# A change to a kernel

A Trainium2 kernel in Tile for eight cores. Each change is traced through the code before it is run; then its result is given, and at the end why.

## The inputs

From the reference program:

~~~python
D_MODEL = 2048
BATCH = 1
SEQ = 256
DEPTH = 2
HEAD_DIM = 128
D_MIX = D_MODEL
N_HEADS_A = 10
N_HEADS_B = 6
N_HEADS_C = 8
N_HEADS_D = 8
IDX_HEADS = 16
IDX_DIM = 64
TOPK_MAX = 256
DILATED = ((128, 1), (512, 4), (2048, 16))
BLOCK = 128
ROPE_THETA = 10000.0
EPS = 1e-6
A_Q = N_HEADS_A * HEAD_DIM
IDX_Q = IDX_HEADS * IDX_DIM
B_W = N_HEADS_B * HEAD_DIM
C_W = N_HEADS_C * HEAD_DIM
D_W = N_HEADS_D * HEAD_DIM
SPLIT0 = (A_Q, HEAD_DIM, HEAD_DIM, IDX_Q, IDX_DIM, IDX_HEADS, B_W, B_W, B_W, D_MIX)
SPLIT1 = (C_W, C_W, C_W, D_W, D_W, D_W, N_HEADS_D, D_MIX)
IN0 = sum(SPLIT0)
IN1 = sum(SPLIT1)
kernel_name = 'hybrid_dsa_dilated_stickbreak_fox'
F32 = jnp.float32
_drawn_inputs = setup_float32
def setup_float32(seed: int = 0) -> dict:
    key = jax.random.key(0)
    ks = jax.random.split(key, 10)
    nrm = jax.random.normal
    return {
        'x': nrm(ks[0], (BATCH, SEQ, D_MODEL), F32),
        'norm0': 1.0 + 0.02 * nrm(ks[1], (D_MODEL,), F32),
        'w_in0': nrm(ks[2], (D_MODEL, IN0), F32) * D_MODEL ** -0.5,
        'w_out0': nrm(ks[3], (D_MIX, D_MODEL), F32) * D_MIX ** -0.5,
        'norm1': 1.0 + 0.02 * nrm(ks[4], (D_MODEL,), F32),
        'w_in1': nrm(ks[5], (D_MODEL, IN1), F32) * D_MODEL ** -0.5,
        'b_f1': 2.0 + 0.5 * nrm(ks[6], (N_HEADS_D,), F32),
        'w_out1': nrm(ks[7], (D_MIX, D_MODEL), F32) * D_MIX ** -0.5,
        'norm_f': 1.0 + 0.02 * nrm(ks[8], (D_MODEL,), F32),
    }
def setup_float32(seed=0):
    import zlib
    import numpy as np
    out = dict(_drawn_inputs(seed))
    spreads = {}
    factors = {'norm0': 3.924, 'norm1': 5.709, 'norm_f': 2.864}
    for name, (base, spread) in spreads.items():
        noise = np.random.default_rng([zlib.crc32(name.encode()), seed]).standard_normal(out[name].shape)
        drawn = base * np.exp(spread * noise) if base else spread * noise
        out[name] = __import__('jax').numpy.asarray(drawn.astype(out[name].dtype))
    for name, factor in factors.items():
        out[name] = (out[name] * factor).astype(out[name].dtype)
    return out
def setup_inputs():
    return {k: jnp.asarray(v).astype(jnp.bfloat16) for k, v in setup_float32(0).items()}
~~~

## The kernel

This version passes the check below. Parts that the changes do not touch are left out, as marked.

~~~python
import numpy as np
from contextlib import ExitStack
import ml_dtypes
import concourse.bass as bass
from concourse import mybir
BF = mybir.dt.bfloat16
F32 = mybir.dt.float32
F16 = mybir.dt.float16
AF = mybir.ActivationFunctionType
OP = mybir.AluOpType
AX = mybir.AxisListType
GROUPS = [list(range(8))]
S = 256
D = 2048
SC = 128 ** -0.5
# ... lines 16 to 18 left out
P = 128
def input_shard_spec():
    return {}
def _rope_tab(half):
    p = np.arange(P)
    inv = 10000.0 ** (-(np.arange(half, dtype=np.float64)) / half)
    ang = np.arange(S, dtype=np.float64)[None, :] * inv[p % half][:, None]
    sign = np.where((p % (2 * half)) < half, -1.0, 1.0)[:, None]
    return np.cos(ang).astype(np.float32), (np.sin(ang) * sign).astype(np.float32)
def _tables():
    bf = ml_dtypes.bfloat16
    c128, s128 = _rope_tab(64)
    rope = np.stack([c128, s128], axis=1)
    inv = 10000.0 ** (-(np.arange(32, dtype=np.float64)) / 32)
    ang = np.arange(S, dtype=np.float64)[:, None] * inv[None, :]
    cs, sn = np.cos(ang), np.sin(ang)
    idx = np.concatenate([cs, -sn, sn], 1).reshape(2, P, 96).transpose(1, 0, 2).reshape(P, 192)
    q = np.arange(S)[:, None]
    k = np.arange(S)[None, :]
    dist = q - k
    cnt = ((dist >= 0) & (dist <= 128)).astype(int)
    for dil in (4, 16):
        cnt = cnt + ((dist >= 0) & (dist % dil == 0) & (dist // dil <= 128)).astype(int)
    biasb = np.where(cnt > 0, np.log(np.maximum(cnt, 1)), NEG).astype(np.float32)
# ... lines 43 to 48 stand in the diff
    for c in range(8):
        for b in range(2):
            cm[c, b * 16:(b + 1) * 16] = causal[b * P + 16 * c: b * P + 16 * c + 16]
        full = (causal if c < 5 else biasb).reshape(2, P, S).transpose(1, 0, 2)
        bias[c] = full / BETA
        sel[c, :, 2 * c] = 1.0
        sel[c, :, 16 + 2 * c + 1] = 1.0
        sel[c, :, 32] = 1.0 if c < 5 else 0.0
        sel[c, :, 33] = 0.0 if c < 5 else 1.0
        sel[c, :, 34] = 1.0 if c < 4 else 0.0
# ... lines 59 to 63 left out
    sumsel = np.zeros((P, 2, 32), np.float32)
    for b in range(2):
        for r in range(8):
            for i in range(16):
                sumsel[r * 16 + i, b, b * 16 + i] = 1.0
    nl = np.where(pp >= ff, -1.0, 0.0)
    nu = np.stack([np.where(b * P + pp <= k, -1.0, 0.0) for b in range(2)], 1)
    mkey = np.where(pp < ff, 0.0, NEG)
    mq = np.where(pp >= ff, 0.0, NEG)
    late = np.concatenate([nl, nu.reshape(P, 512), mkey, mq], 1)
# ... lines 74 to 80 stand in the diff
    nc = tc.nc
    tab = {n: nc.inline_tensor(a, name=n + "_tab") for n, a in _tables().items()}
    def after(inst, dep):
        tc.add_manual_dep(inst.ins, dep.ins.name,
                          mybir.DependencyInfo(mybir.DependencyClass.Sync, mybir.DependencyReason.DATA), reason="dma order")
# ... lines 86 to 91 stand in the diff
        pool = st.enter_context(tc.sbuf_pool(name="s", bufs=1))
        tp = st.enter_context(tc.sbuf_pool(name="t", bufs=2))
        pm = st.enter_context(tc.psum_pool(name="pm", bufs=4))
        pa = st.enter_context(tc.psum_pool(name="pa", bufs=2))
        pz_ = st.enter_context(tc.psum_pool(name="pz", bufs=2))
        dma = nc.sync.dma_start
        def ps(shape=(P, 512), dt=F32):
            return pm.tile(list(shape), dt, name="ps", tag="ps")
        def psa(shape, dt=F32):
            return pa.tile(list(shape), dt, name="psa", tag="psa")
        def psz(shape):
            return pz_.tile(list(shape), F32, name="psz", tag="psz")
        def sb(shape, dt, name, tag=None):
# ... lines 105 to 117 stand in the diff
            nsem[0] += 1
            inc = cc.remote_dma_broadcast_einops(dst, src, remote_sem=s, sizes=sizes, **pat)
            cc.wait_inc(s, inc, acquire=[dst])
        AG = "R p f -> S p R f"
        st.enter_context(tc.manual_schedule())
        xs = sb((P, 2, D), BF, "xs", "W0")
        xv = x.rearrange("(b p) d -> p b d", p=P)
        identb = sb((P, P), BF, "identb")
        gr = sb((16, P), BF, "gr")
        w0v = ins["w_in0"].rearrange("(k p) n -> p k n", p=P)
        w1v = ins["w_in1"].rearrange("(k p) n -> p k n", p=P)
        w_ix = sb((P, 16, 208), BF, "w_ix")
        H = D // 2
        def xload(i):
            dma(out=xs[:, :, i * 512:i * 512 + 512], in_=xv[:, :, i * 512:i * 512 + 512])
        def wload(i):
            ks = slice(i * 4, i * 4 + 4)
# ... lines 135 to 137 left out
        dma(out=identb[:], in_=tab["ident"][:, :])
        dma(out=gr[:], in_=ins["norm0"].rearrange("(k p) -> k p", p=P))
# ... lines 140 to 146 left out
        sel = sb((P, 64), F32, "sel")
        idxt = sb((P, 192), F32, "idxt")
        dma(out=idxt[:], in_=tab["idx"][:, :])
        dma(out=sel[:], in_=tab["sel"][bass.ds(pid, 1), :, :].rearrange("a p f -> (a p) f"))
        sel_iw = sel[:, 0:32].rearrange("p (a h) -> p a h", a=2)
        fA, fB, fC, fD = (sel[:, 32 + i:33 + i] for i in range(4))
        sel_f = sel[:, 40:56].rearrange("p (a h) -> p a h", a=2)
# ... lines 154 to 173 stand in the diff
        def warm(n):
            for _ in range(n):
                nc.tensor.matmul(pw[:], wz[:, 0:128], wz[:], start=True, stop=True)
        warm(6)
        ones = sb((P, 1), BF, "ones")
        nc.gpsimd.memset(ones[:], 1.0)
        epst = sb((P, 1), F32, "epst")
        nc.gpsimd.memset(epst[:], EPS)
        nones = sb((P, P), F16, "nones")
# ... lines 183 to 187 left out
        nc.gpsimd.tensor_copy(ident, identb[:])
        identh = sb((P, P), F16, "identh")
        def rstd(ss, nm, bias):
            r = sb((P, 1), F32, nm)
            nc.scalar.activation(r[:], ss, AF.Ln, scale=1.0 / D, bias=bias)
            nc.scalar.activation(r[:], r[:], AF.Exp, scale=-0.5)
            return r
        def rstd_newton(ss, nm, n):
            v, r, t, r2 = (sb((P, n), F32, nm + c) for c in "vrtw")
# ... lines 197 to 206 stand in the diff
        g0 = sb((P, 16), F32, "g0")
        sq4 = sb((P, 4), F32, "sq4")
        junk = sb((P, 2, H), BF, "junk")
        pgt = psa((P, 16), BF)
        def xchunk(k0, n):
            pt = ps((P, n, 256), BF)
            for k in range(k0, k0 + n):
                for b in range(2):
                    nc.tensor.transpose(pt[:, k - k0, b * P:(b + 1) * P], xs[:, b, k * P:(k + 1) * P], identb[:])
            if k0 == 0:
                nc.tensor.transpose(pgt[:], gr[:], identb[0:16, 0:16])
                nc.vector.tensor_copy(g0[:], pgt[:])
            for k in range(k0, k0 + n):
                nc.scalar.activation(ht[:, k, :], pt[:, k - k0, :], AF.Copy, scale=g0[:, k:k + 1])
# ... lines 221 to 234 stand in the diff
        def ix_range(k0, k1, bs=(0, 1)):
            for k in range(k0, k1):
# ... lines 237 to 242 stand in the diff
        xchunk(6, 2)
        ix_range(2, 4)
        xchunk(8, 2)
        xchunk(10, 2)
        ix_range(4, 6)
        xchunk(12, 2)
# ... lines 249 to 255 stand in the diff
        ix_range(11, 16, (1,))
        iqk = sb((P, 2, 2, P), F32, "iqk")
        iw = sb((P, 2, 2), F32, "iw")
        def idx_rope(b):
            v4 = pix[b][:, 0:192].rearrange("p (h a i) -> p h a i", h=3, a=2)
            m1 = tp.tile([P, 3, 2, 32], F32, name="m1")
            m2 = tp.tile([P, 3, 2, 32], F32, name="m2")
            it = tp.tile([P, 192], F32, name="it")
            cb = idxt[:, 96 * b:96 * b + 32].unsqueeze(1).unsqueeze(1).to_broadcast([P, 3, 2, 32])
            nc.vector.tensor_tensor(out=m1[:], in0=v4, in1=cb, op=OP.mult)
# ... lines 266 to 270 left out
        def idx_w(b):
            wsel = tp.tile([P, 2, 16], F32, name="wsel")
            nc.vector.tensor_tensor(out=wsel[:], in0=pix[b][:, 192:208].unsqueeze(1).to_broadcast([P, 2, 16]), in1=sel_iw, op=OP.mult)
            nc.vector.tensor_reduce(out=iw[:, b, :], in_=wsel[:], op=OP.add, axis=AX.X)
        def idx_transpose(b, it):
            p = ps((P, 2, P))
            nc.tensor.transpose(p[:, 0, :], it[:, 0:128], ident)
            for h in range(2):
                nc.tensor.transpose(p[64 * h:64 * h + 64, 1, :], it[:, 128:192], ident)
            nc.scalar.copy(iqk[:, b], p[:])
        def idx_dots(b):
            nk = P * (b + 1)
            pd = [ps((P, b + 1, P)) for _ in range(2)]
            for h in range(2):
                hs = slice(64 * h, 64 * h + 64)
                nc.tensor.matmul(pd[h][:], iqk[hs, b, 0, :], iqk[hs, 0:b + 1, 1, :], start=True, stop=True)
            f = [q[:].rearrange("p a k -> p (a k)") for q in pd]
            t0 = tp.tile([P, S], F32, name="t0")
            t1 = tp.tile([P, S], F32, name="t1")
            nc.scalar.activation(t1[:, 0:nk], f[1], AF.Relu)
            nc.vector.tensor_scalar(out=t0[:, 0:nk], in0=f[0], scalar1=0.0, scalar2=iw[:, b, 0:1], op0=OP.max, op1=OP.mult)
            return nc.vector.scalar_tensor_tensor(out=sc[:, b, 0:nk], in0=t1[:, 0:nk], scalar=iw[:, b, 1:2], in1=t0[:, 0:nk],
                                                  op0=OP.mult, op1=OP.add)
        def bcast(r, b0, n, dst):
            p = ps((P, n * P))
            for b in range(n):
# ... lines 297 to 367 stand in the diff
            nc.vector.max(out=m8[:], in_=swk[cur][:])
            nc.vector.match_replace(out=swk[1 - cur][:], in_to_replace=m8[:], in_values=swk[cur][:], imm_value=-3.0e38)
# ... lines 370 to 419 stand in the diff
        def silu_act(ge_):
            g, e = ge_
            nc.scalar.activation(e[:], e[:], AF.Exp, scale=-1.0)
            nc.scalar.activation(e[:], e[:], AF.Ln, bias=1.0)
            nc.scalar.activation(e[:], e[:], AF.Exp, scale=-1.0)
# ... lines 425 to 527 stand in the diff
        g1 = sb((P, 2), F32, "g1")
        nc.vector.tensor_copy(g1[:], gb1[:])
        x1 = [sb((P, 2, P), F16, "x1%d" % b) for b in range(2)]
        msgs = [sb((P, 2, P), F16, "msg%d" % b) for b in range(2)]
        sends, sqs = [], []
        def oproj0(b):
            sq = tp.tile([P, 2, P], BF, name="sq")
            po = [ps((P, P)) for _ in range(2)]
            for j in range(2):
# ... lines 537 to 543 left out
                s_ = nc.vector.tensor_scalar(out=msgs[b][:, j, :], in0=po[j][:], scalar1=g1[:, j:j + 1], scalar2=None, op0=OP.mult)
                nc.scalar.square(sq[:, j, :], po[j][:])
                nc.scalar.copy(x1[b][:, j, :], po[j][:])
            sends.append(s_)
            exchange(ev1[b][:], msgs[b][:].rearrange("p j s -> p (j s)"), repeat=AG)
            sqs.append(sq)
        def sumsq(b):
            pss = ps((P, 1))
            for j in range(2):
                nc.tensor.matmul(pss[:], sqs[b][:, j, :], ones[:], start=j == 0, stop=j == 1)
            mss = sb((P, 1), F32, "mss%d" % b)
            fin = nc.vector.tensor_copy(mss[:], pss[:])
# ... lines 556 to 566 stand in the diff
        lfh = sb((P, 2, 2), F16, "lfh")
        rbc1 = sb((P, S), F32, "rbc1")
        y1 = [sb((P, 2, P), F16, "y1%d" % b) for b in range(2)]
        BS = [slice(0, P), slice(P, S)]
        RB = [rbc1[:, BS[b]].unsqueeze(1).to_broadcast([P, 2, P]) for b in range(2)]
        r1 = [None, None]
        def ch(b, k):
            return ev1[b][:, k // 2, (k % 2) * P:(k % 2 + 1) * P]
        def proj(w, b, p=None, hs=(0, 1)):
            p = p or psa((P, 2, P))
# ... lines 577 to 588 left out
        def fproj1(b):
            p = ps((P, 8))
            for k in range(16):
                nc.tensor.matmul(p[:], ch(b, k), w_f[:, k, :], start=k == 0, stop=k == 15)
            return p
# ... lines 594 to 604 left out
        def forget_in(b, p):
            fl = tp.tile([P, 8], F32, name="fl")
            la = tp.tile([P, 8], F32, name="la")
            nc.vector.scalar_tensor_tensor(out=fl[:], in0=p[:], scalar=r1[b][:], in1=bff[:], op0=OP.mult, op1=OP.add)
            nc.scalar.activation(la[:], fl[:], AF.Abs)
            nc.scalar.activation(la[:], la[:], AF.Exp, scale=-1.0)
            nc.scalar.activation(la[:], la[:], AF.Ln, bias=1.0)
            return fl, la
        def forget_out(b, fl, la):
            lt = tp.tile([P, 2, 8], F32, name="lt")
            lf = tp.tile([P, 2], F32, name="lf")
            nc.vector.scalar_tensor_tensor(out=la[:], in0=fl[:], scalar=0.0, in1=la[:], op0=OP.min, op1=OP.subtract)
            nc.vector.tensor_tensor(out=lt[:], in0=la[:].unsqueeze(1).to_broadcast([P, 2, 8]), in1=sel_f, op=OP.mult)
            nc.vector.tensor_reduce(out=lf[:], in_=lt[:], op=OP.add, axis=AX.X)
            nc.vector.tensor_copy(lfh[:, b, :], lf[:])
# ... lines 620 to 637 left out
        def forget_z(b):
            nk = P * (b + 1)
            pz = ps((P, 2, nk))
# ... lines 641 to 649 left out
        def soft1(b, pz):
            nk = P * (b + 1)
            mx = tp.tile([P, 2], F32, name="mx1")
            sm = tp.tile([P, 2], F32, name="sm1")
            pr = tp.tile([P, 2, S], F16, name="pr1", tag="A")
# ... lines 655 to 673 left out
        def out1_res(b):
            po = [ps((P, P)) for _ in range(2)]
# ... lines 676 to 693 left out
        def finish(b, r2):
            for hf in range(2):
                hs = slice(hf * H, (hf + 1) * H)
                for j in range(2):
# ... lines 698 to 700 left out
                    if eng is nc.scalar:
                        nc.scalar.activation(o, i, AF.Copy, scale=r2[:])
                    else:
                        eng.tensor_scalar(out=o, in0=i, scalar1=r2[:], scalar2=None, op0=OP.mult)
                dma(out=outs[0][0, b * P:(b + 1) * P, hs], in_=ob[:, b, hs])
        gps = [None, None]
        gs = [None, None]
        def gate1(b, h, k0=0, k1=16):
            if h == 0 and k0 == 0:
                gps[b] = psa((P, 2, P))
# ... lines 711 to 717 stand in the diff
            exchange(ev2[b][h][:], y1[b][:, h, :], repeat=AG)
        pq0 = psa((P, 2, P))
        proj(w_q1, 0, pq0, (0,))
# ... lines 721 to 749 stand in the diff
        wc0 = stick_w(0, pd0)
        kmul(1, pk1)
        gate1(0, 0, 0, 8)
        pc1, pd1 = stick(1)
        gate1(0, 0, 8, 12)
# ... lines 755 to 759 left out
        pr0, sm0 = soft1(0, pz0)
        pr1, sm1 = soft1(1, pz1)
        sp1 = soft_plus_max(1, pc1, ez1)
        dg0 = diag(sm0, fD)
        suffix(1, pd1, sp1)
        wc1 = stick_w(1, pd1)
        dg1 = diag(sm1, fD)
        silu1(0)
        pt0 = ptrans(0, pr0, dg0)
# ... lines 769 to 771 left out
        pt1 = ptrans(1, pr1, dg1)
# ... lines 773 to 781 left out
        for h in range(2):
            po = ps((P, P))
# ... lines 784 to 788 left out
        for h in range(2):
            po = ps((P, P))
# ... lines 791 to 811 left out
~~~

## The check

Each version is built for the chip and then run in the instruction-level simulator with its race detector on. The run must end, and the outputs must be finite and agree with the reference within bounds. A version can fail by a data race, a semaphore race, a deadlock, NaN or inf, wrong values, a read of memory that it has not written, or a refusal by the build. The simulator fills memory that was never written with NaN and refuses most reads of bytes that still belong to an earlier tile. Tile gives a tile its slot at its first write; tiles of one tag take their slots in the order in which the code first writes them, while other ready work may be reordered; a deadlock over slots is found when the kernel is built.

## Change 1, to the kernel above

~~~diff
--- before.py
+++ after.py
@@ -43,6 +43,15 @@
     causal = np.where(dist >= 0, 0.0, NEG).astype(np.float32)
     pp = np.arange(P)[:, None]
     ff = np.arange(P)[None, :]
+    half = np.arange(64, dtype=np.float64)
+    ang = np.arange(S, dtype=np.float64)[:, None] * (10000.0 ** (-half / 64))[None, :]
+    rot = np.stack([np.cos(ang), np.cos(ang), -np.sin(ang), np.sin(ang)], 1) * SC ** 0.5
+    plain = np.stack([np.ones_like(ang), np.ones_like(ang), 0 * ang, 0 * ang], 1)
+    kvt = np.zeros((8, P, 2, 2, 4, 64), np.float16)
+    for c in range(8):
+        kind = (rot, rot) if c < 3 else (plain, plain) if c < 6 else (rot, plain)
+        for i in range(2):
+            kvt[c, :, :, i] = kind[i].reshape(2, P, 4, 64).transpose(1, 0, 2, 3)
     cm = np.zeros((8, 32, S), np.float32)
     sel = np.zeros((8, P, 64), np.float32)
     bias = np.zeros((8, P, 2, S), np.float32)
@@ -74,7 +83,7 @@
     out = {
         "ident": ident.astype(bf), "idx": idx.astype(np.float32), "rope": (rope * SC ** 0.5).astype(np.float32),
         "sumsel": sumsel.reshape(P, 64).astype(np.float32), "late": late.astype(bf),
-        "sel": sel, "cm": cm, "bias": bias.reshape(8, P, 2 * S).astype(bf),
+        "sel": sel, "cm": cm.astype(bf), "kvt": kvt.reshape(8, P, 1024), "bias": bias.reshape(8, P, 2 * S).astype(bf),
     }
     return {n: np.ascontiguousarray(a) for n, a in out.items()}
 def kernel(tc, ins, outs):
@@ -86,6 +95,7 @@
     pid = nc.sync.partition_id()
     isb = ((pid + 3) >> 3) & 1
     isd = (pid >> 2) & 1
+    iskv = 1 - (((pid + 2) >> 3) & 1)
     x = ins["x"][0]
     nc.scalar.preload_act_table_set("natural_log_exp_and_others")
     with ExitStack() as st:
@@ -105,13 +115,14 @@
             return pool.tile(list(shape), dt, name=name, tag=tag or name)
         scr = sb((P, 2, S), F32, "scr")
         mska = sb((P, 2, S), BF, "mska")
+        evkv = sb((P, 8, 512), F16, "evkv")
         ev0 = [[sb((P, 8, P), F16, "ev0%d%d" % (b, h)) for h in range(2)] for b in range(2)]
         ev1 = [sb((P, 8, 256), F16, "ev1%d" % b) for b in range(2)]
         es1 = [sb((P, 8, 1), F32, "es1%d" % b) for b in range(2)]
         ev2 = [[sb((P, 8, P), F16, "ev2%d%d" % (b, h)) for h in range(2)] for b in range(2)]
         ev3 = [[sb((P, 8, 65), F32, "ev3%d%d" % (b, j)) for j in range(2)] for b in range(2)]
-        shared = [scr, mska] + ev0[0] + ev0[1] + ev1 + es1 + ev2[0] + ev2[1] + ev3[0] + ev3[1]
-        cc = st.enter_context(tc.collective(replica_groups=GROUPS, shared_outs=[t[:] for t in shared], sems=18))
+        shared = [scr, mska, evkv] + ev0[0] + ev0[1] + ev1 + es1 + ev2[0] + ev2[1] + ev3[0] + ev3[1]
+        cc = st.enter_context(tc.collective(replica_groups=GROUPS, shared_outs=[t[:] for t in shared], sems=19))
         nsem = [0]
         def exchange(dst, src, sizes=None, **pat):
             s = cc.sems[nsem[0]]
@@ -154,20 +165,16 @@
         def slab(name, src, off, tag=None):
             t = sb((P, 16, 256), BF, name, tag)
             return t, dma(out=t[:], in_=src[:, :, bass.ds(off, 256)])
-        w_q, _ = slab("w_q", w0v, pid * 256 + isb * 1360, "W1")
-        rope = sb((P, 2, S), F32, "rope")
-        dma(out=rope[:], in_=tab["rope"][:, :, :])
+        w_kv, _ = slab("w_kv", w0v, iskv * (pid * 256 + 2128) + 1280, "W2")
+        kvt_t = sb((P, 1024), F16, "kvt")
+        dma(out=kvt_t[:], in_=tab["kvt"][bass.ds(pid, 1), :, :].rearrange("a p f -> (a p) f"))
+        kvt = kvt_t[:].rearrange("p (b h c i) -> p b h c i", b=2, h=2, c=4)
         sumsel_t = sb((P, 64), F32, "sumsel")
         dma(out=sumsel_t[:], in_=tab["sumsel"][:, :])
         sumsel = sumsel_t[:].rearrange("p (b i) -> p b i", b=2)
-        cm = sb((32, S), F32, "cm")
+        cm = sb((32, S), BF, "cm")
         dma(out=cm[:], in_=tab["cm"][bass.ds(pid, 1), :, :].rearrange("a p f -> (a p) f"))
-        w_k, _ = slab("w_k", w0v, isb * (pid * 256 + 848) + 1280, "W2")
-        xsl = sb((P, 2, 256), BF, "xsl")
-        dma(out=xsl[:], in_=xv[:, :, bass.ds(pid * 256, 256)])
-        bias_t = sb((P, 2 * S), BF, "bias")
-        dma(out=bias_t[:], in_=tab["bias"][bass.ds(pid, 1), :, :].rearrange("a p f -> (a p) f"))
-        bias = bias_t[:].rearrange("p (b n) -> p b n", b=2)
+        w_q, _ = slab("w_q", w0v, pid * 256 + isb * 1360, "W1")
         wz = sb((P, 512), BF, "wz")
         nc.vector.memset(wz[:], 0.0)
         pw = psa((P, 512))
@@ -197,10 +204,10 @@
             nc.gpsimd.tensor_scalar(out=v[:], in0=ss, scalar1=1.0 / D, scalar2=EPS, op0=OP.mult, op1=OP.add)
             nc.scalar.activation(r[:], v[:], AF.Ln)
             nc.scalar.activation(r[:], r[:], AF.Exp, scale=-0.5)
-            nc.vector.tensor_tensor(out=t[:], in0=r[:], in1=r[:], op=OP.mult)
-            nc.vector.tensor_tensor(out=t[:], in0=t[:], in1=v[:], op=OP.mult)
-            nc.vector.tensor_scalar(out=t[:], in0=t[:], scalar1=-0.5, scalar2=1.5, op0=OP.mult, op1=OP.add)
-            nc.vector.tensor_tensor(out=r2[:], in0=t[:], in1=r[:], op=OP.mult)
+            nc.gpsimd.tensor_tensor(out=t[:], in0=r[:], in1=r[:], op=OP.mult)
+            nc.gpsimd.tensor_tensor(out=t[:], in0=t[:], in1=v[:], op=OP.mult)
+            nc.gpsimd.tensor_scalar(out=t[:], in0=t[:], scalar1=-0.5, scalar2=1.5, op0=OP.mult, op1=OP.add)
+            nc.gpsimd.tensor_tensor(out=r2[:], in0=t[:], in1=r[:], op=OP.mult)
             return r2
         ht = sb((P, 16, S), F16, "ht", "W5")
         lo = sb((P, 16, S), BF, "lo", "W3")
@@ -221,14 +228,18 @@
             for k in range(k0, k0 + n):
                 nc.vector.scalar_tensor_tensor(out=lo[:, k, :], in0=pt[:, k - k0, :], scalar=g0[:, k:k + 1], in1=ht[:, k, :],
                                                op0=OP.mult, op1=OP.subtract)
+        junkp = sb((P, H), F32, "junkp")
         def square(i, eng):
             hf, b = i // 2, i % 2
             v = xs[:, b, hf * H:(hf + 1) * H]
             if eng is nc.scalar:
-                nc.scalar.activation(junk[:, 0, :], v, AF.Square, accum_out=sq4[:, i:i + 1])
+                nc.scalar.activation(junk[:, b, :], v, AF.Square, accum_out=sq4[:, i:i + 1])
             else:
-                nc.vector.tensor_tensor_reduce(out=junk[:, 1, :], in0=v, in1=v, scale=1.0, scalar=0.0, op0=OP.mult, op1=OP.add,
-                                               accum_out=sq4[:, i:i + 1])
+                nc.gpsimd.tensor_tensor(out=junkp[:], in0=v, in1=v, op=OP.mult)
+                n = H // 2
+                while n >= 64:
+                    nc.gpsimd.tensor_tensor(out=junkp[:, 0:n], in0=junkp[:, 0:n], in1=junkp[:, n:2 * n], op=OP.add)
+                    n //= 2
         pix = [psz((P, 208)) for _ in range(2)]
         def ix_mm(k, b, hi):
             nc.tensor.matmul(pix[b][:], hi[:, k, b * P:(b + 1) * P], w_ix[:, k, :], start=(k == 0 and hi is ht), stop=(k == 15 and hi is lo))
@@ -237,6 +248,7 @@
                 for hi in (ht, lo):
                     for b in bs:
                         ix_mm(k, b, hi)
+        square(0, nc.gpsimd)
         for k0, n in ((0, 1), (1, 1), (2, 2), (4, 2)):
             xchunk(k0, n)
         ix_range(0, 2)
@@ -249,7 +261,7 @@
         ix_range(6, 8)
         xchunk(14, 2)
         nc.gpsimd.tensor_copy(identh[:], ident)
-        for i in range(3):
+        for i in range(1, 4):
             square(i, nc.scalar)
         ix_range(8, 11)
         ix_range(11, 16, (0,))
@@ -297,71 +309,70 @@
                 nc.tensor.matmul(p[:, b * P:(b + 1) * P], r[:, b0 + b:b0 + b + 1].to_broadcast([P, P]), ident, start=True, stop=True)
             nc.scalar.copy(dst, p[:])
         rbc = sb((P, S), F32, "rbc")
-        pq = [psa((P, S)) for _ in range(2)]
-        def fproj(p, w, h, ks):
-            for k in ks:
-                nc.tensor.matmul(p[h][:], w[:, k, h * P:(h + 1) * P], ht[:, k, :], start=k == 0, stop=k == 15)
-        def qproj(h, ks):
-            fproj(pq, w_q, h, ks)
+        pkv = [psa((P, S)) for _ in range(2)]
+        def kvproj(b, k0, k1):
+            for k in range(k0, k1):
+                nc.tensor.matmul(pkv[b][:], ht[:, k, b * P:(b + 1) * P], w_kv[:, k, :], start=k == 0, stop=k == 15)
         it0 = idx_rope(0)
-        idx_w(0)
+        nc.vector.tensor_reduce(out=sq4[:, 0:1], in_=junkp[:, 0:64], op=OP.add, axis=AX.X)
         idx_transpose(0, it0)
         it1 = idx_rope(1)
+        idx_w(0)
         idx_w(1)
-        qproj(0, range(4))
-        idx_dots(0)
-        idx_transpose(1, it1)
-        square(3, nc.scalar)
         ss0 = sb((P, 2), F32, "ss0")
         nc.gpsimd.tensor_tensor(out=ss0[:], in0=sq4[:, 0:2], in1=sq4[:, 2:4], op=OP.add)
-        qproj(0, range(4, 7))
+        kvproj(0, 0, 4)
+        idx_transpose(1, it1)
+        idx_dots(0)
+        r0 = rstd_newton(ss0[:], "r0", 2)
+        kvproj(0, 4, 6)
         last_score = idx_dots(1)
-        r0 = rstd_newton(ss0[:], "r0", 2)
         exchange(scr[:], sc[:], rearrange="R (S p) b n -> S (R p) b n", sizes={"p": 16})
+        kvproj(0, 6, 16)
+        bcast(r0, 0, 2, rbc[:])
+        psum_s = ps((32, S))
+        nc.tensor.matmul(psum_s[:], identb[0:32, 0:32], cm[:], start=True, stop=False)
+        kvproj(1, 0, 6)
+        nc.tensor.matmul(psum_s[:], sumsel[:, 1, :], scr[:, 1, :], start=False, stop=False)
+        nc.tensor.matmul(psum_s[:, 0:P], sumsel[:, 0, :], scr[:, 0, 0:P], start=False, stop=True)
+        kvproj(1, 6, 16)
+        rope = sb((P, 2, S), F32, "rope")
+        d_ = dma(out=rope[:], in_=tab["rope"][:, :, :])
+        after(d_, last_score)
+        w_g, _ = slab("w_g", w0v, pid * 256 + 4944)
+        xsl = sb((P, 2, 256), BF, "xsl")
+        dma(out=xsl[:], in_=xv[:, :, bass.ds(pid * 256, 256)])
+        bias_t = sb((P, 2 * S), BF, "bias")
+        dma(out=bias_t[:], in_=tab["bias"][bass.ds(pid, 1), :, :].rearrange("a p f -> (a p) f"))
+        bias = bias_t[:].rearrange("p (b n) -> p b n", b=2)
+        kvm = sb((P, 2, 2, P), F16, "kvm")
+        v0 = pkv[0][:].rearrange("p (h a i) -> p h a i", h=2, a=2)
+        kv1 = sb((P, 2, 2, 64), F32, "kv1")
+        kv2 = sb((P, 2, 2, 64), F32, "kv2")
+        cs = [kvt[:, b, :, 0:2, :].rearrange("p h a i -> p h (a i)") for b in range(2)]
+        nc.vector.scalar_tensor_tensor(out=kv1[:].rearrange("p h a i -> p h (a i)"), in0=pkv[0][:].rearrange("p (h n) -> p h n", h=2), scalar=r0[:, 0:1], in1=cs[0], op0=OP.mult, op1=OP.mult)
+        for a in range(2):
+            nc.vector.scalar_tensor_tensor(out=kv2[:, :, a, :], in0=v0[:, :, 1 - a, :], scalar=r0[:, 0:1], in1=kvt[:, 0, :, 2 + a, :],
+                                           op0=OP.mult, op1=OP.mult)
+        nc.vector.tensor_tensor(out=kvm[:, :, 0, :], in0=kv1[:].rearrange("p h a i -> p h (a i)"),
+                                in1=kv2[:].rearrange("p h a i -> p h (a i)"), op=OP.add)
+        v1_ = pkv[1][:].rearrange("p (h a i) -> p h a i", h=2, a=2)
+        kv3 = sb((P, 2, 2, 64), F32, "kv3")
+        kv4 = sb((P, 2, 2, 64), F32, "kv4")
+        nc.scalar.activation(kv3[:], v1_, AF.Copy, scale=r0[:, 1:2])
+        for a in range(2):
+            nc.scalar.activation(kv4[:, :, a, :], v1_[:, :, 1 - a, :], AF.Copy, scale=r0[:, 1:2])
         identA = sb((P, P), BF, "identA")
         identB = sb((P, P), F16, "identB")
+        nc.vector.tensor_scalar(out=identA[:], in0=identb[:], scalar1=fA, scalar2=None, op0=OP.mult)
+        nc.gpsimd.tensor_tensor(out=kv3[:].rearrange("p h a i -> p h (a i)"), in0=kv3[:].rearrange("p h a i -> p h (a i)"), in1=cs[1], op=OP.mult)
+        nc.gpsimd.tensor_tensor(out=kv4[:].rearrange("p h a i -> p h (a i)"), in0=kv4[:].rearrange("p h a i -> p h (a i)"), in1=kvt[:, 1, :, 2:4, :].rearrange("p h a i -> p h (a i)"), op=OP.mult)
+        last_kv = nc.gpsimd.tensor_tensor(out=kvm[:, :, 1, :], in0=kv3[:].rearrange("p h a i -> p h (a i)"),
+                                          in1=kv4[:].rearrange("p h a i -> p h (a i)"), op=OP.add)
+        exchange(evkv[:], kvm[:].rearrange("p h b n -> p (h b n)"), repeat=AG)
         nc.gpsimd.tensor_scalar(out=identB[:], in0=identb[:], scalar1=BETA, scalar2=None, op0=OP.mult)
-        rA = sb((P, 2), F32, "rA")
-        rB = sb((P, 2), F32, "rB")
-        nc.vector.tensor_scalar(out=identA[:], in0=identb[:], scalar1=fA, scalar2=None, op0=OP.mult)
-        nc.vector.tensor_scalar(out=rA[:], in0=r0[:], scalar1=fA, scalar2=None, op0=OP.mult)
-        nc.vector.tensor_scalar(out=rB[:], in0=r0[:], scalar1=fB, scalar2=None, op0=OP.mult)
-        qproj(0, range(7, 16))
-        psum_s = ps((32, S))
-        qproj(1, range(0, 2))
-        bcast(r0, 0, 2, rbc[:])
-        pzs = []
-        for b in range(2):
-            nk = P * (b + 1)
-            pz = psz((P, 2, nk))
-            nc.tensor.matmul(pz[:], identB[:], bias[:, b, 0:nk].unsqueeze(1).to_broadcast([P, 2, nk]), start=True, stop=False)
-            pzs.append(pz)
-        nc.tensor.matmul(psum_s[:], sumsel[:, 1, :], scr[:, 1, :], start=True, stop=False)
-        nc.tensor.matmul(psum_s[:, 0:P], sumsel[:, 0, :], scr[:, 0, 0:P], start=False, stop=True)
-        qproj(1, range(2, 16))
-        for i in range(2):
-            nc.vector.tensor_tensor(out=rope[:, i, :], in0=rope[:, i, :], in1=rbc[:], op=OP.mult)
-        w_v, d_ = slab("w_v", w0v, isb * (pid * 256 + 1616) + 1280, "W4")
-        after(d_, last_score)
-        w_g, _ = slab("w_g", w0v, pid * 256 + 4944)
-        w_o0, _ = slab("w_o0", ins["w_out0"].rearrange("(k p) n -> p k n", p=P), pid * 256)
-        w_f = sb((P, 16, 8), BF, "w_f")
-        dma(out=w_f[:], in_=w1v[:, :, 6144:6152])
-        def rope_half(out, src, last):
-            sw = tp.tile([P, S], F32, name="sw")
-            t1 = tp.tile([P, S], F32, name="rt1")
-            nc.scalar.copy(sw[0:64], src[64:128])
-            nc.scalar.copy(sw[64:128], src[0:64])
-            nc.scalar.copy(t1[:], src[:])
-            nc.gpsimd.tensor_tensor(out=sw[:], in0=sw[:], in1=rope[:, 1, :], op=OP.mult)
-            nc.gpsimd.tensor_tensor(out=t1[:], in0=t1[:], in1=rope[:, 0, :], op=OP.mult)
-            return lambda: last.tensor_tensor(out=out, in0=t1[:], in1=sw[:], op=OP.add)
-        qT = sb((P, 2, S), F16, "qT")
-        kr = [sb((P, S), F16, "kr%d" % h) for h in range(2)]
-        rope_half(qT[:, 0, :], pq[0], nc.gpsimd)()
         swk = [sb((32, S), F32, "swk%d" % i) for i in range(2)]
-        nc.vector.tensor_tensor(out=swk[1][:], in0=psum_s[:], in1=rbc[0:32, :], op=OP.mult)
-        nc.vector.tensor_tensor(out=swk[0][:], in0=swk[1][:], in1=cm[:], op=OP.add)
+        nc.vector.tensor_tensor(out=swk[0][:], in0=psum_s[:], in1=rbc[0:32, :], op=OP.mult)
         cur = 0
         for rnd in range(8):
             m8 = tp.tile([32, 8], F32, name="m8")
@@ -370,50 +381,130 @@
             cur = 1 - cur
         mrow = sb((32, S), BF, "mrow")
         last_mask = nc.vector.tensor_scalar(out=mrow[:], in0=swk[cur][:], scalar1=-2.0e38, scalar2=NEG, op0=OP.is_gt, op1=OP.mult)
-        rope_half(qT[:, 1, :], pq[1], nc.gpsimd)()
-        pk = [psa((P, S)) for _ in range(2)]
-        fproj(pk, w_k, 0, range(16))
-        fproj(pk, w_k, 1, range(16))
-        rope_half(kr[0][:], pk[0], nc.gpsimd)()
-        last = rope_half(kr[1][:], pk[1], nc.vector)
+        def fproj(w, h):
+            p = psa((P, S))
+            for k in range(16):
+                nc.tensor.matmul(p[:], w[:, k, h * P:(h + 1) * P], ht[:, k, :], start=k == 0, stop=k == 15)
+            return p
+        for i in range(2):
+            nc.gpsimd.tensor_tensor(out=rope[:, i, :], in0=rope[:, i, :], in1=rbc[:], op=OP.mult)
+        def rope_half(out, src):
+            sw = tp.tile([P, S], F32, name="sw")
+            t1 = tp.tile([P, S], F32, name="rt1")
+            nc.scalar.copy(sw[0:64], src[64:128])
+            nc.scalar.copy(sw[64:128], src[0:64])
+            nc.scalar.copy(t1[:], src[:])
+            nc.gpsimd.tensor_tensor(out=sw[:], in0=sw[:], in1=rope[:, 1, :], op=OP.mult)
+            nc.gpsimd.tensor_tensor(out=t1[:], in0=t1[:], in1=rope[:, 0, :], op=OP.mult)
+            nc.gpsimd.tensor_tensor(out=out, in0=t1[:], in1=sw[:], op=OP.add)
+        qT = sb((P, 2, S), F16, "qT")
+        for h in range(2):
+            rope_half(qT[:, h, :], fproj(w_q, h))
+        pzs = []
+        for b in range(2):
+            nk = P * (b + 1)
+            pz = psz((P, 2, nk))
+            nc.tensor.matmul(pz[:], identB[:], bias[:, b, 0:nk].unsqueeze(1).to_broadcast([P, 2, nk]), start=True, stop=False)
+            pzs.append(pz)
+        b40 = sb((P, 1), F32, "b40")
+        nc.gpsimd.memset(b40[:], 40.0)
+        gte = [[sb((P, S), F32, "gt%d%d" % (h, i)) for i in range(2)] for h in range(2)]
+        pg0 = fproj(w_g, 0)
+        nc.scalar.copy(gte[0][0][:], pg0[:])
+        nc.gpsimd.tensor_tensor(out=gte[0][0][:], in0=gte[0][0][:], in1=rbc[:], op=OP.mult)
+        nc.scalar.activation(gte[0][1][:], gte[0][0][:], AF.Relu, bias=b40[:])
+        nc.scalar.activation(gte[0][1][:], gte[0][1][:], AF.Exp, scale=-1.0, bias=b40[:])
+        nc.scalar.activation(gte[0][1][:], gte[0][1][:], AF.Ln, bias=1.0)
+        nc.scalar.activation(gte[0][1][:], gte[0][1][:], AF.Exp, scale=-1.0)
+        nc.gpsimd.tensor_tensor(out=gte[0][1][:], in0=gte[0][0][:], in1=gte[0][1][:], op=OP.mult)
+        pg1 = fproj(w_g, 1)
+        kt = sb((P, 2, S), F16, "kt")
+        vt = sb((P, 2, S), F16, "vt")
+        units = evkv[:].rearrange("p r (u n) -> p (r u) n", u=2)
+        isa = 1 - isb
+        pb = (pid + 3) & 3
+        for h in range(2):
+            dma(out=kt[:, h:h + 1, :], in_=units[:, bass.ds((isa * 12 + isb * (pb * 2 + h)) & 15, 1), :])
+        for h in range(2):
+            dma(out=vt[:, h:h + 1, :], in_=units[:, bass.ds((isa * 13 + isb * (pb * 2 + 6 + h)) & 15, 1), :])
+        kr = [sb((P, S), F16, "kr%d" % h) for h in range(2)]
+        for h in range(2):
+            pt = ps((P, S), F16)
+            for b in range(2):
+                nc.tensor.transpose(pt[:, b * P:(b + 1) * P], kt[:, h, b * P:(b + 1) * P], identh[:])
+            nc.scalar.copy(kr[h][:], pt[:])
         exchange(mska[:], mrow[:], repeat="R (b p) n -> S (R p) b n", sizes={"b": 2, "p": 16})
-        last()
-        q2 = sb((P, 2, S), F16, "q2")
-        nc.scalar.activation(q2[:, 0, :], qT[:, 1, :], AF.Copy, scale=fA)
-        nc.scalar.activation(q2[:, 1, :], qT[:, 1, :], AF.Copy, scale=fB)
-        w_q1, d_q1 = slab("w_q1", w1v, pid * 256 + isd * 2048, "W0")
-        after(d_q1, last_mask)
-        w_k1 = sb((P, 16, 256), BF, "w_k1", "W1")
-        kcol = pid * 256 + isd * 2048 + 1024
-        dma(out=w_k1[:, 0:8, :], in_=w1v[:, 0:8, bass.ds(kcol, 256)])
+        g_, e_ = gte[1]
+        nc.vector.tensor_tensor(out=g_[:], in0=pg1[:], in1=rbc[:], op=OP.mult)
+        nc.vector.tensor_scalar(out=e_[:], in0=g_[:], scalar1=-40.0, scalar2=None, op0=OP.max)
+        nc.scalar.activation(e_[:], e_[:], AF.Exp, scale=-1.0)
+        nc.scalar.activation(e_[:], e_[:], AF.Ln, bias=1.0)
+        nc.scalar.activation(e_[:], e_[:], AF.Exp, scale=-1.0)
+        for b in range(2):
+            nk = P * (b + 1)
+            for h in range(2):
+                nc.tensor.matmul(pzs[b][:, h, :], qT[:, h, b * P:(b + 1) * P], kr[h][:, 0:nk], start=False, stop=False)
+        for b in range(2):
+            nk = P * (b + 1)
+            nc.tensor.matmul(pzs[b][:], identA[:], mska[:, b, 0:nk].unsqueeze(1).to_broadcast([P, 2, nk]), start=False, stop=True)
+        w_o0, d_ = slab("w_o0", ins["w_out0"].rearrange("(k p) n -> p k n", p=P), pid * 256)
+        after(d_, last_mask)
         gb1 = sb((P, 2), BF, "gb1")
         dma(out=gb1[:], in_=ins["norm1"][bass.ds(pid * 256, 256)].rearrange("(j p) -> p j", j=2))
-        late = sb((P, 896), BF, "late")
-        dma(out=late[:], in_=tab["late"][:, :])
-        bfb = sb((P, 8), BF, "bfb")
-        dma(out=bfb[:], in_=ins["b_f1"][:].unsqueeze(0).to_broadcast([P, 8]))
-        gfb = sb((P, 256), BF, "gfb")
-        dma(out=gfb[:], in_=ins["norm_f"][bass.ds(pid * 256, 256)].unsqueeze(0).to_broadcast([P, 256]))
-        vt = sb((P, 2, 384), F16, "vt")
-        def vproj(p, b, ks):
-            for k in ks:
-                nc.tensor.matmul(p[:], ht[:, k, b * P:(b + 1) * P], w_v[:, k, :], start=k == 0, stop=k == 15)
-        def vfix(b, p):
-            nc.scalar.activation(vt[:, b, 0:128], p[:, 0:128], AF.Copy, scale=rB[:, b:b + 1])
-            nc.scalar.activation(vt[:, b, 128:256], p[:, 128:256], AF.Copy, scale=rA[:, b:b + 1])
-            nc.scalar.activation(vt[:, b, 256:384], p[:, 128:256], AF.Copy, scale=r0[:, b:b + 1])
-        def gproj(b, h):
-            pg[b][h] = psa((P, P))
-            for k in range(16):
-                nc.tensor.matmul(pg[b][h][:], w_g[:, k, h * P:(h + 1) * P], ht[:, k, b * P:(b + 1) * P], start=k == 0, stop=k == 15)
-        pva = ps((P, 256))
-        vproj(pva, 0, range(16))
-        vfix(0, pva)
-        pg = [[None, None], [None, None]]
-        gproj(0, 0)
-        def silu_in(pv, rb, n=1):
-            g = tp.tile([P, n, P], F32, name="sg%d" % n, bufs=4 if n == 1 else 2)
-            e = tp.tile([P, n, P], F32, name="se%d" % n, bufs=4 if n == 1 else 2)
+        w_q1 = sb((P, 16, 256), BF, "w_q1", "W0")
+        w_k1 = sb((P, 16, 256), BF, "w_k1", "W1")
+        qcol = pid * 256 + isd * 2048
+        dma(out=w_q1[:, 0:8, :], in_=w1v[:, 0:8, bass.ds(qcol, 256)])
+        y0 = [sb((P, 2, P), F16, "y0%d" % b) for b in range(2)]
+        def soft0(b):
+            nk = P * (b + 1)
+            mx = tp.tile([P, 2], F32, name="mx")
+            sm = tp.tile([P, 2], F32, name="sm")
+            pr = tp.tile([P, 2, S], F16, name="pr", tag="B")
+            nc.vector.tensor_reduce(out=mx[:], in_=pzs[b][:], op=OP.max, axis=AX.X, negate=True)
+            for h in range(2):
+                nc.scalar.activation(pr[:, h, 0:nk], pzs[b][:, h, :], AF.Exp, bias=mx[:, h:h + 1], accum_out=sm[:, h:h + 1])
+            return pr, sm
+        def diag(sm, scalar=None):
+            dg = tp.tile([P, 2, P], F16, name="dg")
+            nc.vector.reciprocal(out=sm[:], in_=sm[:])
+            for h in range(2):
+                if scalar is None:
+                    nc.vector.tensor_scalar(out=dg[:, h, :], in0=identh[:], scalar1=sm[:, h:h + 1], scalar2=None, op0=OP.mult)
+                else:
+                    nc.vector.tensor_scalar(out=dg[:, h, :], in0=identh[:], scalar1=sm[:, h:h + 1], scalar2=scalar, op0=OP.mult, op1=OP.mult)
+            return dg
+        def ptrans(b, pr, dg):
+            pt = ps((P, 2, b + 1, P))
+            for h in range(2):
+                for kb in range(b + 1):
+                    nc.tensor.matmul(pt[:, h, kb, :], pr[:, h, kb * P:(kb + 1) * P], dg[:, h, :], start=True, stop=True)
+            return pt
+        def send0(b, pT):
+            po = [ps((P, P)) for _ in range(2)]
+            for h in range(2):
+                for kb in range(b + 1):
+                    nc.tensor.matmul(po[h][:], vt[:, h, kb * P:(kb + 1) * P], pT[:, h, kb, :], start=kb == 0, stop=kb == b)
+            for h in range(2):
+                s_ = nc.vector.tensor_tensor(out=y0[b][:, h, :], in0=po[h][:], in1=gte[h][1][:, b * P:(b + 1) * P], op=OP.mult)
+                exchange(ev0[b][h][:], y0[b][:, h, :], repeat=AG)
+            return s_
+        pr0, sm0 = soft0(0)
+        pr1, sm1 = soft0(1)
+        nc.vector.tensor_tensor(out=e_[:], in0=g_[:], in1=e_[:], op=OP.mult)
+        dg0 = diag(sm0)
+        pt0 = ptrans(0, pr0, dg0)
+        pT0 = tp.tile([P, 2, 2, P], F16, name="pT")
+        nc.vector.tensor_copy(pT0[:, :, 0:1, :], pt0[:])
+        dg1 = diag(sm1)
+        pt1 = ptrans(1, pr1, dg1)
+        pT1 = tp.tile([P, 2, 2, P], F16, name="pT")
+        nc.scalar.copy(pT1[:], pt1[:])
+        send0(0, pT0)
+        sy1 = send0(1, pT1)
+        def silu_in(pv, rb):
+            g = tp.tile([P, 2, P], F32, name="sg")
+            e = tp.tile([P, 2, P], F32, name="se")
             nc.vector.tensor_tensor(out=g[:], in0=pv, in1=rb, op=OP.mult)
             nc.vector.tensor_scalar(out=e[:], in0=g[:], scalar1=-40.0, scalar2=None, op0=OP.max)
             return g, e
@@ -425,103 +516,13 @@
         def silu_out(ge_):
             g, e = ge_
             nc.vector.tensor_tensor(out=e[:], in0=g[:], in1=e[:], op=OP.mult)
-        def gate_in(b, h):
-            return silu_in(pg[b][h][:].unsqueeze(1), rbc[:, b * P:(b + 1) * P].unsqueeze(1))
-        ge = [[None, None], [None, None]]
-        ge[0][0] = gate_in(0, 0)
-        for b in range(2):
-            nk = P * (b + 1)
-            qs = slice(b * P, (b + 1) * P)
-            pz = pzs[b]
-            nc.tensor.matmul(pz[:, 0, :], qT[:, 0, qs], kr[0][:, 0:nk], start=False, stop=False)
-            for i in range(2):
-                nc.tensor.matmul(pz[:, 1, :], q2[:, i, qs], kr[i][:, 0:nk], start=False, stop=False)
-        for b in range(2):
-            nk = P * (b + 1)
-            nc.tensor.matmul(pzs[b][:], identA[:], mska[:, b, 0:nk].unsqueeze(1).to_broadcast([P, 2, nk]), start=False, stop=True)
-        y0 = [sb((P, 2, P), F16, "y0%d" % b) for b in range(2)]
-        def soft0(b):
-            nk = P * (b + 1)
-            mx = tp.tile([P, 2], F32, name="mx")
-            sm = tp.tile([P, 2], F32, name="sm")
-            pr = tp.tile([P, 2, S], F16, name="pr", tag="B")
-            nc.vector.tensor_reduce(out=mx[:], in_=pzs[b][:], op=OP.max, axis=AX.X, negate=True)
-            for h in range(2):
-                nc.scalar.activation(pr[:, h, 0:nk], pzs[b][:, h, :], AF.Exp, bias=mx[:, h:h + 1], accum_out=sm[:, h:h + 1])
-            return pr, sm
-        def diag(sm, scalar=None):
-            dg = tp.tile([P, 2, P], F16, name="dg")
-            nc.vector.reciprocal(out=sm[:], in_=sm[:])
-            for h in range(2):
-                if scalar is None:
-                    nc.vector.tensor_scalar(out=dg[:, h, :], in0=identh[:], scalar1=sm[:, h:h + 1], scalar2=None, op0=OP.mult)
-                else:
-                    nc.vector.tensor_scalar(out=dg[:, h, :], in0=identh[:], scalar1=sm[:, h:h + 1], scalar2=scalar, op0=OP.mult, op1=OP.mult)
-            return dg
-        def ptrans(b, pr, dg):
-            pt = ps((P, 2, b + 1, P))
-            for h in range(2):
-                for kb in range(b + 1):
-                    nc.tensor.matmul(pt[:, h, kb, :], pr[:, h, kb * P:(kb + 1) * P], dg[:, h, :], start=True, stop=True)
-            return pt
-        def pv0(b, pT):
-            po = ps((P, 2, P))
-            for h in range(2):
-                for kb in range(b + 1):
-                    for sl in ((0, 1), (2,))[h]:
-                        nc.tensor.matmul(po[:, h, :], vt[:, kb, sl * P:(sl + 1) * P], pT[:, h, kb, :],
-                                         start=(kb == 0 and sl != 1), stop=(kb == b and sl != 0))
-            return po
-        silu_act(ge[0][0])
-        pr0, sm0 = soft0(0)
-        gproj(0, 1)
-        pr1, sm1 = soft0(1)
-        dg0 = diag(sm0)
-        ge[0][1] = gate_in(0, 1)
-        silu_act(ge[0][1])
-        gproj(1, 0)
-        pt0 = ptrans(0, pr0, dg0)
-        gproj(1, 1)
-        pT0 = tp.tile([P, 2, 2, P], F16, name="pT")
-        nc.vector.tensor_copy(pT0[:, :, 0:1, :], pt0[:])
-        po0 = pv0(0, pT0)
-        silu_out(ge[0][0])
-        dg1 = diag(sm1)
-        silu_out(ge[0][1])
-        ge[1][0] = gate_in(1, 0)
-        silu_act(ge[1][0])
-        for h in range(2):
-            sy0 = nc.vector.tensor_tensor(out=y0[0][:, h, :], in0=po0[:, h, :], in1=ge[0][h][1][:, 0, :], op=OP.mult)
-            exchange(ev0[0][h][:], y0[0][:, h, :], repeat=AG)
-        ge[1][1] = gate_in(1, 1)
-        silu_act(ge[1][1])
-        pvb = [ps((P, P)) for _ in range(2)]
-        def vcol1(c):
-            for k in range(16):
-                nc.tensor.matmul(pvb[c][:], ht[:, k, P:S], w_v[:, k, c * P:(c + 1) * P], start=k == 0, stop=k == 15)
-        def vslot(i, rr):
-            nc.vector.tensor_scalar(out=vt[:, 1, i * P:(i + 1) * P], in0=pvb[min(i, 1)][:], scalar1=rr[:, 1:2], scalar2=None, op0=OP.mult)
-        vcol1(0)
-        vslot(0, rB)
-        pt1 = ptrans(1, pr1, dg1)
-        pT1 = tp.tile([P, 2, 2, P], F16, name="pT")
-        nc.scalar.copy(pT1[:], pt1[:])
-        vcol1(1)
-        vslot(1, rA)
-        vslot(2, r0)
-        silu_out(ge[1][0])
-        silu_out(ge[1][1])
-        po1 = [ps((P, P)) for _ in range(2)]
-        for h in range(2):
-            for kb in range(2):
-                for sl in ((0, 1), (2,))[h]:
-                    nc.tensor.matmul(po1[h][:], vt[:, kb, sl * P:(sl + 1) * P], pT1[:, h, kb, :], start=(kb == 0 and sl != 1), stop=(kb == 1 and sl != 0))
-        for h in range(2):
-            nc.vector.tensor_tensor(out=y0[1][:, h, :], in0=po1[h][:], in1=ge[1][h][1][:, 0, :], op=OP.mult)
-            exchange(ev0[1][h][:], y0[1][:, h, :], repeat=AG)
-        d_ = dma(out=w_k1[:, 8:16, :], in_=w1v[:, 8:16, bass.ds(kcol, 256)])
-        after(d_, sy0)
+        d_ = dma(out=w_q1[:, 8:16, :], in_=w1v[:, 8:16, bass.ds(qcol, 256)])
+        after(d_, sy1)
         vcol = pid * 256 + isd * 2048 + 2048
+        late = sb((P, 896), BF, "late")
+        bfb = sb((P, 8), BF, "bfb")
+        gfb = sb((P, 256), BF, "gfb")
+        w_f = sb((P, 16, 8), BF, "w_f")
         nl = late[:, 0:128]
         nu = late[:, 128:640].rearrange("p (b k) -> p b k", b=2)
         mk = late[:, 640:896].rearrange("p (b k) -> p b k", b=2)
@@ -556,11 +557,11 @@
             exchange(es1[b][:], mss[:], repeat=AG)
             return fin
         oproj0(0)
+        d_ = dma(out=w_k1[:], in_=w1v[:, :, bass.ds(qcol + 1024, 256)])
+        after(d_, sends[0])
         oproj0(1)
         bff = sb((P, 8), F32, "bff")
-        nc.gpsimd.tensor_copy(bff[:], bfb[:])
         gff = sb((P, 256), F32, "gff")
-        nc.gpsimd.tensor_copy(gff[:], gfb[:])
         qT1 = sb((P, 2, S), F16, "qT1")
         kT1b = sb((P, 2, S), F16, "kT1b")
         v1 = sb((P, 2, 256), F16, "v1")
@@ -711,7 +712,7 @@
             for k in range(k0, k1):
                 nc.tensor.matmul(gps[b][:, h, :], w_g1[:, k, h * P:(h + 1) * P], ch(b, k), start=k == 0, stop=k == 15)
         def silu1(b):
-            gs[b] = silu_in(gps[b][:], RB[b], 2)
+            gs[b] = silu_in(gps[b][:], RB[b])
             silu_act(gs[b])
         def send1(b, h, po):
             nc.vector.tensor_tensor(out=y1[b][:, h, :], in0=po[:], in1=gs[b][1][:, h, :], op=OP.mult)
@@ -721,29 +722,35 @@
         rms1(0)
         last_es = sumsq(1)
         proj(w_q1, 0, pq0, (1,))
-        w_g1, d_ = slab("w_g1", w1v, pid * 256 + 6152, "W3")
+        d_ = dma(out=bfb[:], in_=ins["b_f1"][:].unsqueeze(0).to_broadcast([P, 8]))
         after(d_, last_es)
+        dma(out=w_f[:], in_=w1v[:, :, 6144:6152])
+        dma(out=late[:], in_=tab["late"][:, :])
+        dma(out=gfb[:], in_=ins["norm_f"][bass.ds(pid * 256, 256)].unsqueeze(0).to_broadcast([P, 256]))
+        w_g1, _ = slab("w_g1", w1v, pid * 256 + 6152, "W3")
         w_v1, _ = slab("w_v1", w1v, vcol, "W2")
         w_o1, _ = slab("w_o1", ins["w_out1"].rearrange("(k p) n -> p k n", p=P), pid * 256, "W4")
-        pf0 = fproj1(0)
         bcast(r1[0], 0, 1, rbc1[:, BS[0]])
-        fl0, la0 = forget_in(0, pf0)
         pk0 = proj(w_k1, 0)
+        nc.gpsimd.tensor_copy(bff[:], bfb[:])
+        nc.gpsimd.tensor_copy(gff[:], gfb[:])
         qmul(0, pq0)
         rms1(1)
-        forget_out(0, fl0, la0)
         pq1 = psa((P, 2, P))
         proj(w_q1, 1, pq1, (0,))
         kmul(0, pk0)
+        pf0 = fproj1(0)
         pf1 = fproj1(1)
         bcast(r1[1], 0, 1, rbc1[:, BS[1]])
         pc0, pd0 = stick(0)
         proj(w_q1, 1, pq1, (1,))
         ez0 = soft_plus(0, pc0)
+        fl0, la0 = forget_in(0, pf0)
         fl1, la1 = forget_in(1, pf1)
         qmul(1, pq1)
         pk1 = proj(w_k1, 1, None, (0,))
         sp0 = soft_plus_max(0, pc0, ez0)
+        forget_out(0, fl0, la0)
         forget_out(1, fl1, la1)
         proj(w_k1, 1, pk1, (1,))
         suffix(0, pd0, sp0)
~~~

### Trace

1. Hunks in order.
   - Tables: new `kvt`, and `cm` goes to bf16.
   - `iskv` is added.
   - `evkv` joins `shared`, and sems go from 18 to 19.
   - Loads: `w_kv` (tag W2), `kvt_t`, `w_q` (W1). The `rope`, `xsl` and `bias` loads move later.
   - Newton steps move to gpsimd. `square(0)` moves to gpsimd with `junkp`.
   - `pkv` replaces the k/v projections, followed by an exchange, `kt`/`vt` and transposes.
   - `cm` enters `psum_s` by matmul.
   - Gates become `gte`. Attention is restated per head.
   - `w_k1`, `late`, `bfb`, `gfb`, `w_f` load later. `forget_in(0)` and `fproj1(0)` move later.

2. Do the kv columns cover the heads? SPLIT0 puts A's k at 1280, A's v at 1408, B's k at 3408, B's v at 4176 and the gate at 4944. `iskv` is 0 for pid 6 and 7, so the offset is 1280 (k, then v). Pid 0 gives 2128+1280 = 3408, pid 3 gives 768+3408 = 4176, and pid 5 gives 4688, ending at 4944. The `kind` table has rot for c<3, plain for c<6, then (rot, plain), which agrees.

3. Is the rotation right? `kvt[c,:,:,i]` takes a (P,2,4,64) block, so the layout is b, h, c, i, 1024 elements in all. Slots 0 and 1 are cos; slots 2 and 3 are -sin and +sin. For a=0, kv2 = x2·(-sin); for a=1, x1·sin; kv1 = x·cos. The sum is the rotation times `SC**0.5`, and the rope table for q carries the other `SC**0.5`. Plain gives x·1 + 0. Block 1 does the same with ScalarE copies out of PSUM, then gpsimd on SBUF only. Both blocks carry r0 per token as a [P,1] scalar. `kvm` is fully written before the send: `[:, :, 0, :]` by vector, `[:, :, 1, :]` by gpsimd.

4. Does the unit index pick the right slice? `units` has index 2r+u. For A, 12 is core 6 k and 13 is core 6 v. For pid 5, 6, 7, pb is 0, 1, 2: k units 0..5 (cores 0-2), v units 6..11 (cores 3-5). All stay below 16. `kt[:,h,b*P:(b+1)*P]` is tokens by dims; its transpose into `pt` (F16, matching `identh`) gives dims by keys. `vt[:,h,kb*P:]` serves as lhsT with token partitions. This closes.

5. Semaphores: scr 1, evkv 1, mska 1, ev0 4, ev1 2, es1 2, ev2 4, ev3 4, which totals 19 and equals `sems=19`. Each exchange has its own semaphore, with `acquire=[dst]`; the `kt`/`vt` DMAs read `evkv` after that acquire in program order. `evkv` has its own name and tag in a bufs=1 pool, so no earlier tile lies there.

6. Square 0: `junkp` holds 1024 products; n runs 512, 256, 128, 64, each in place over disjoint halves. The vector reduce of `[:, 0:64]` fills `sq4[:, 0:1]` before `ss0`. Scalar squares 1..3 fill columns 1..3, so every column is written. Newton operands are all SBUF, legal on gpsimd.

7. Top-k: `psum_s` starts with a bf16 identity matmul over all 32x256, then the fp32 `scr` matmuls add. The start covers the third matmul's columns too, so has_written accumulates as the Trainium skill's PSUM page describes. Then (score+NEG)·r replaces score·r+NEG: r is positive and valid entries have 0 added, so the order among valid keys holds. `swk[0]` is written before round 0 reads it; round 0 writes `swk[1]`; after 8 rounds cur is 0.

8. Gate 0: relu(g+40), then exp(40 - that) = exp(-max(g,-40)), Ln with bias 1, Exp with -1, times g. This is silu. The largest value is exp(40), finite. Gate 1 gets its final multiply before `send0`. The gates are [dim, token], matching `po`, and `rbc` scales by token column.

9. Softmax banks: `pzs` starts with the bias over [P,2,nk], then q·k per head, then the mask with stop. On B cores `identA` is zero and the mask finite. pz for b=1 is 2·256·4 = 2048 bytes, one bank.

10. Slots of psa (2): pw, pgt, pkv0, pkv1, q0, q1, pg0, pg1, pq0. Each third tile waits on readers (vector kv1/kv2, scalar kv3/kv4, rope copies, gate reads) that need no later PE work. psz: pix, then pzs after `idx_w(1)`. W tags: w_kv then w_v1, w_q then w_k1, xs then w_q1; readers of the former come earlier in code.

11. Slots of ps (4) near `stick(0)`: pf0, pf1, the bcast tile, then what `stick` takes. If `pc0` and `pd0` are both ps tiles, five tiles are named while pf0 is held until `forget_in(0, pf0)`, after `soft_plus(0, pc0)`. Could pd0 wait on pf0? The bcast tile frees after its scalar copy, which needs nothing later, and slots come from a free pool, so four live tiles fit: pf0, pf1, pc0, pd0. Both `forget_in` calls precede `stick(1)`. The body of `stick` is left out, so its own tile count and order cannot be set down; this stays a residual doubt.

12. Late loads: `bfb` is loaded before the gpsimd copy to `bff`, which precedes `forget_in`. `w_f` precedes `fproj1(0)`. `late` is written before `stick(0)`. `gfb` precedes its copy to `gff`. `fl` and `la` have two buffers for two live tiles each; `silu_in` keeps two of shape [P,2,P]. `w_k1` is written whole after `sends[0]`, before `proj(w_k1, 0)`. `xsl` loads well before `oproj0`.

13. Sync queue: `kt` waits on peers' `evkv`, which every core sends before its own mask exchange and without needing `kt`; `w_o0` waits on `last_mask`, a vector result independent of that queue's later entries. No cycle shows.

14. Weighing: no certain fault appears. The riskiest new access is the dynamic `kt`/`vt` read of `evkv`, closed by `cc.wait_inc(s, inc, acquire=[dst])` and an index within 16 units. The remaining risk is the ps slots around `stick(0)`. The forecast is a pass.

Verdict before the run: it passes the check (chance of passing: 71 in 100).

### Result

The version passed the check.

## Why change 1 passed

A near version was refused by the build:

~~~text
AssertionError: scalar_tensor_tensor: in1 lowers to [[768, 128], [192, 2], [0, 2], [1, 64]], which has 3 free dimensions of more than one element; the compiler back end takes at most two besides the partition dimension (contiguous dimensions merge: slice or rearrange the operand so that they do, or issue one scalar_tensor_tensor per outer index) (the compiler back end: "ScalarTensorTensor instruction requires 2D or 3D inputs")
~~~

From that version to this one (the hunks that bear on the fault; 3 others are left out):

~~~diff
--- before.py
+++ after.py
@@ -46,11 +46,11 @@
     half = np.arange(64, dtype=np.float64)
     ang = np.arange(S, dtype=np.float64)[:, None] * (10000.0 ** (-half / 64))[None, :]
-    rot = np.stack([np.cos(ang), -np.sin(ang), np.sin(ang)], 1) * SC ** 0.5
-    plain = np.stack([np.ones_like(ang), 0 * ang, 0 * ang], 1)
-    kvt = np.zeros((8, P, 2, 2, 3, 64), np.float16)
+    rot = np.stack([np.cos(ang), np.cos(ang), -np.sin(ang), np.sin(ang)], 1) * SC ** 0.5
+    plain = np.stack([np.ones_like(ang), np.ones_like(ang), 0 * ang, 0 * ang], 1)
+    kvt = np.zeros((8, P, 2, 2, 4, 64), np.float16)
     for c in range(8):
         kind = (rot, rot) if c < 3 else (plain, plain) if c < 6 else (rot, plain)
         for i in range(2):
-            kvt[c, :, :, i] = kind[i].reshape(2, P, 3, 64).transpose(1, 0, 2, 3)
+            kvt[c, :, :, i] = kind[i].reshape(2, P, 4, 64).transpose(1, 0, 2, 3)
     cm = np.zeros((8, 32, S), np.float32)
     sel = np.zeros((8, P, 64), np.float32)
@@ -167,7 +167,7 @@
             return t, dma(out=t[:], in_=src[:, :, bass.ds(off, 256)])
         w_kv, _ = slab("w_kv", w0v, iskv * (pid * 256 + 2128) + 1280, "W2")
-        kvt_t = sb((P, 768), F16, "kvt")
+        kvt_t = sb((P, 1024), F16, "kvt")
         dma(out=kvt_t[:], in_=tab["kvt"][bass.ds(pid, 1), :, :].rearrange("a p f -> (a p) f"))
-        kvt = kvt_t[:].rearrange("p (b h c i) -> p b h c i", b=2, h=2, c=3)
+        kvt = kvt_t[:].rearrange("p (b h c i) -> p b h c i", b=2, h=2, c=4)
         sumsel_t = sb((P, 64), F32, "sumsel")
         dma(out=sumsel_t[:], in_=tab["sumsel"][:, :])
@@ -350,8 +350,8 @@
         kv1 = sb((P, 2, 2, 64), F32, "kv1")
         kv2 = sb((P, 2, 2, 64), F32, "kv2")
-        cs = [kvt[:, b, :, 0, :].unsqueeze(2).to_broadcast([P, 2, 2, 64]) for b in range(2)]
-        nc.vector.scalar_tensor_tensor(out=kv1[:], in0=v0, scalar=r0[:, 0:1], in1=cs[0], op0=OP.mult, op1=OP.mult)
+        cs = [kvt[:, b, :, 0:2, :].rearrange("p h a i -> p h (a i)") for b in range(2)]
+        nc.vector.scalar_tensor_tensor(out=kv1[:].rearrange("p h a i -> p h (a i)"), in0=pkv[0][:].rearrange("p (h n) -> p h n", h=2), scalar=r0[:, 0:1], in1=cs[0], op0=OP.mult, op1=OP.mult)
         for a in range(2):
-            nc.vector.scalar_tensor_tensor(out=kv2[:, :, a, :], in0=v0[:, :, 1 - a, :], scalar=r0[:, 0:1], in1=kvt[:, 0, :, 1 + a, :],
+            nc.vector.scalar_tensor_tensor(out=kv2[:, :, a, :], in0=v0[:, :, 1 - a, :], scalar=r0[:, 0:1], in1=kvt[:, 0, :, 2 + a, :],
                                            op0=OP.mult, op1=OP.mult)
         nc.vector.tensor_tensor(out=kvm[:, :, 0, :], in0=kv1[:].rearrange("p h a i -> p h (a i)"),
@@ -366,6 +366,6 @@
         identB = sb((P, P), F16, "identB")
         nc.vector.tensor_scalar(out=identA[:], in0=identb[:], scalar1=fA, scalar2=None, op0=OP.mult)
-        nc.gpsimd.tensor_tensor(out=kv3[:], in0=kv3[:], in1=cs[1], op=OP.mult)
-        nc.gpsimd.tensor_tensor(out=kv4[:], in0=kv4[:], in1=kvt[:, 1, :, 1:3, :], op=OP.mult)
+        nc.gpsimd.tensor_tensor(out=kv3[:].rearrange("p h a i -> p h (a i)"), in0=kv3[:].rearrange("p h a i -> p h (a i)"), in1=cs[1], op=OP.mult)
+        nc.gpsimd.tensor_tensor(out=kv4[:].rearrange("p h a i -> p h (a i)"), in0=kv4[:].rearrange("p h a i -> p h (a i)"), in1=kvt[:, 1, :, 2:4, :].rearrange("p h a i -> p h (a i)"), op=OP.mult)
         last_kv = nc.gpsimd.tensor_tensor(out=kvm[:, :, 1, :], in0=kv3[:].rearrange("p h a i -> p h (a i)"),
                                           in1=kv4[:].rearrange("p h a i -> p h (a i)"), op=OP.add)
~~~

The fault that this version avoids, and that the message reports for the near version, is operand shape in the new rotation of block 0. `scalar_tensor_tensor` takes at most two free dimensions of more than one element besides the partition; that rule comes from the message. In the near version the table held one cosine copy, and `cs` broadcast it with `.unsqueeze(2).to_broadcast([P, 2, 2, 64])`. That lowered to `[[768, 128], [192, 2], [0, 2], [1, 64]]`: the step 0 dimension cannot merge with the step 1 one, so three remain.

Here `kvt` stores cosine twice, so `kvt[:, b, :, 0:2, :].rearrange("p h a i -> p h (a i)")` has steps 256 and 1 with counts 2 and 128: two free dimensions. The output and `pkv[0][:].rearrange("p (h n) -> p h n", h=2)` are viewed the same way, and the sines move to slots 2 and 3, read as `2 + a` and `2:4`.

The three hunks of that diff that are left out are not shown here. The near version's build stopped at the operand, so no run tests those hunks separately.

On a chip. No chip run of this version is shown, and a pass in the simulator leaves that open.

The trace in hindsight. The deciding fact was nearest to step 3, which checked the rotation's values and scalars but not the dimension count of the `scalar_tensor_tensor` operands, the point on which the near version was refused. Steps 2, 4 and 5 closed the columns, units and 19 semaphores correctly.

In step 13, "`kt` waits on peers' `evkv`, which every core sends before its own mask exchange" is sound, and so is "`w_o0` waits on `last_mask`, a vector result independent of that queue's later entries"; it only omits that `last_mask` needs `psum_s` and so `scr`; still no cycle. The inputs of `psum_s` are loaded or exchanged earlier in the code than `w_o0`, so the step's claim holds.

Step 11 could not see the left-out body of `stick` and took `pc0` and `pd0` as ps tiles only as a supposition; the pass settles that no slot deadlock occurs there.

To carry over. When a change feeds a sliced or broadcast table to `scalar_tensor_tensor`, lower each operand to steps and counts and check that at most two free dimensions remain after merging.
